# A change to a kernel

A Trainium2 kernel in raw Bass. Each change is traced through the code before it is run; then its result is given, and at the end why.

## The inputs

From the reference program:

~~~python
D_MODEL = 1024
BATCH = 1
SEQ = 1024
DEPTH = 1
SB_HEADS = 8
SB_HEAD_DIM = 64
SB_WIDTH = SB_HEADS * SB_HEAD_DIM
SB_QBLOCK = 128
DN_HEADS = 8
DN_KEY_DIM = 64
DN_VAL_DIM = 128
DN_QK_WIDTH = DN_HEADS * DN_KEY_DIM
DN_V_WIDTH = DN_HEADS * DN_VAL_DIM
DN_CONV_CH = 2 * DN_QK_WIDTH + DN_V_WIDTH
DN_CONV_WIDTH = 4
DN_CHUNK = 64
D_FF = 2816
FFN_CONV_WIDTH = 3
NORM_EPS = 1e-6
L2_EPS = 1e-6
IN_SIZES = (3 * SB_WIDTH, DN_CONV_CH, DN_V_WIDTH, DN_HEADS, DN_HEADS, 2 * D_MODEL)
IN_WIDTH = int(sum(IN_SIZES))
IN_SPLITS = tuple(int(s) for s in np.cumsum(IN_SIZES)[:-1])
kernel_name = "hybrid_stickbreak_gdn_convffn_block"
_drawn_inputs = setup_inputs
def setup_inputs(seed: int = 0) -> dict:
    key = jax.random.key(seed)
    ks = jax.random.split(key, 24)
    f32 = jnp.float32
    nrm = lambda k, shape, fan_in: jax.random.normal(k, shape, f32) * (fan_in ** -0.5)
    gain = lambda k, shape: 1.0 + 0.02 * jax.random.normal(k, shape, f32)
    x = jax.random.normal(ks[0], (BATCH, SEQ, D_MODEL), f32)
    c = jax.random.normal(ks[1], (BATCH, D_MODEL), f32)
    w_ada = nrm(ks[2], (DEPTH, D_MODEL, 6 * D_MODEL), D_MODEL)
    b_ada = 0.02 * jax.random.normal(ks[3], (DEPTH, 6 * D_MODEL), f32)
    norm1_w = gain(ks[4], (DEPTH, D_MODEL))
    w_in = nrm(ks[5], (DEPTH, D_MODEL, IN_WIDTH), D_MODEL)
    dn_conv_w = nrm(ks[6], (DEPTH, DN_CONV_WIDTH, DN_CONV_CH), DN_CONV_WIDTH)
    dn_A_log = jnp.log(jax.random.uniform(ks[7], (DEPTH, DN_HEADS), f32, 1.0, 16.0))
    dt = jnp.exp(jax.random.uniform(ks[8], (DEPTH, DN_HEADS), f32, jnp.log(0.001), jnp.log(0.1)))
    dn_dt_bias = dt + jnp.log(-jnp.expm1(-dt))
    dn_norm_w = gain(ks[9], (DEPTH, DN_VAL_DIM))
    w_proj_sb = nrm(ks[10], (DEPTH, SB_WIDTH, D_MODEL), SB_WIDTH)
    w_proj_dn = nrm(ks[11], (DEPTH, DN_V_WIDTH, D_MODEL), DN_V_WIDTH)
    w_out = nrm(ks[12], (DEPTH, D_MODEL, D_MODEL), D_MODEL)
    norm2_w = gain(ks[13], (DEPTH, D_MODEL))
    w_ffn_in = nrm(ks[14], (DEPTH, D_MODEL, 2 * D_FF), D_MODEL)
    ffn_conv_w = nrm(ks[15], (DEPTH, FFN_CONV_WIDTH, 2 * D_FF), FFN_CONV_WIDTH)
    ffn_conv_b = 0.02 * jax.random.normal(ks[16], (DEPTH, 2 * D_FF), f32)
    w_ffn_out = nrm(ks[17], (DEPTH, D_FF, D_MODEL), D_FF)
    final_norm_w = gain(ks[18], (D_MODEL,))
    return {"x": x, "c": c, "w_ada": w_ada, "b_ada": b_ada, "norm1_w": norm1_w, "w_in": w_in,
            "dn_conv_w": dn_conv_w, "dn_A_log": dn_A_log, "dn_dt_bias": dn_dt_bias,
            "dn_norm_w": dn_norm_w, "w_proj_sb": w_proj_sb, "w_proj_dn": w_proj_dn, "w_out": w_out,
            "norm2_w": norm2_w, "w_ffn_in": w_ffn_in, "ffn_conv_w": ffn_conv_w,
            "ffn_conv_b": ffn_conv_b, "w_ffn_out": w_ffn_out, "final_norm_w": final_norm_w}
def setup_inputs(seed=0):
    import zlib
    import numpy as np
    out = dict(_drawn_inputs(seed))
    spreads = {}
    factors = {'norm1_w': 4.805,
     'dn_norm_w': 8.0,
     'norm2_w': 12.351,
     'ffn_conv_b': 15.165,
     'final_norm_w': 8.489}
    for name, (base, spread) in spreads.items():
        noise = np.random.default_rng([zlib.crc32(name.encode()), seed]).standard_normal(out[name].shape)
        drawn = base * np.exp(spread * noise) if base else spread * noise
        out[name] = __import__('jax').numpy.asarray(drawn.astype(out[name].dtype))
    for name, factor in factors.items():
        out[name] = (out[name] * factor).astype(out[name].dtype)
    return out
~~~

## The kernel

This version passes the check below. Parts that the changes do not touch are left out, as marked.

~~~python
import concourse.bass as bass
from concourse import mybir
from contextlib import ExitStack
F32 = mybir.dt.float32
F32R = mybir.dt.float32r
BF16 = mybir.dt.bfloat16
ALU = mybir.AluOpType
ACT = mybir.ActivationFunctionType
AX = mybir.AxisListType
P = 128
D = 1024
S = 1024
KD = D // P
HALF = 512
EPS = 1e-6
HEADS = 8
N_PROJ = 53
B_DN, B_Z, B_SB, B_GATE = 1, 17, 25, 37
W_EXTRA = 4
BLK = KD * P + W_EXTRA
D_FF = 2816
KF = D_FF // P
NEG = -1e30
C_IDENT, C_ONES, C_ONES64, C_INCL, C_STRICT, C_SEL = 0, 128, 256, 384, 512, 640
# ... lines 25 to 28 left out
def three(hi_w, lo_w, hi_x, lo_x):
    return ((hi_w, hi_x), (hi_w, lo_x), (lo_w, hi_x))
def as_f32(ap):
    return ap.bitcast(F32)
class Scope:
    def __init__(self, nc, name, side="left"):
        self.nc, self.name, self.side, self.stack = nc, name, side, ExitStack()
        self.signals = []
    def sb(self, name, shape, dt=F32):
        return self.stack.enter_context(self.nc.sbuf_tensor(f"{self.name}_{name}", shape, dt, side=self.side))
    def ps(self, name, shape, dt=F32):
        return self.stack.enter_context(self.nc.psum_tensor(f"{self.name}_ps_{name}", shape, dt))
    def sem(self, name):
        signal = self.stack.enter_context(self.nc.semaphore(f"{self.name}_{name}"))
        self.signals.append(signal)
        return signal
    def sems(self, name, n):
        return [self.sem(f"{name}{i}") for i in range(n)]
    def close(self):
        self.stack.close()
        for signal in self.signals:
            self.nc.sync.sem_clear(signal)
def project_a(nc, g, d):
    ph = Scope(nc, "pa")
    PIECE = 4
    xT = ph.sb("xT", [P, KD, S])
    wa, acc = ph.sb("wa", [P, 2, PIECE, D]), ph.sb("acc", [P, 2, D])
    sq, std, rstd = ph.sb("sq", [P, 2, S]), ph.sb("std", [P, S]), ph.sb("rstd", [P, S])
    hf = ph.sb("hf", [P, 2, S])
    c_in = ph.sb("c_in", [P, KD])
    raw = ph.sb("raw", [P, 2, BLK])
    w_hi = ph.sb("w_hi", [P, 2, KD, P], F32R)
    w_lo = ph.sb("w_lo", [P, 2, KD, P], F32R)
    taps = ph.sb("taps", [P, 2, W_EXTRA])
    stage = ph.sb("stage", [P, 2, S])
    ps = [ph.ps(f"s{i}", [P, S]) for i in range(2)]
    ps_ss, ps_mod = ph.ps("ss", [P, S]), ph.ps("mod", [P, 3 * KD])
    ld_small, ld_c, ld_x, ld_a = ph.sem("ld_small"), ph.sem("ld_c"), ph.sems("ld_x", KD), ph.sems("ld_a", 2)
    ld, st = ph.sems("ld", 2), ph.sems("st", 2)
    c_done, acc_free, acc_done, eps_set = (ph.sem(n) for n in ("c_done", "acc_free", "acc_done", "eps_set"))
    sq_done, ss_done, std_done, rstd_done = (ph.sem(n) for n in ("sq_done", "ss_done", "std_done", "rstd_done"))
    mod_done, step, xn_done = (ph.sem(n) for n in ("mod_done", "step", "xn_done"))
    act_h, dve_h, hh_done, hl_done = (ph.sem(n) for n in ("act_h", "dve_h", "hh_done", "hl_done"))
    hi_done, lo_done, mm_done, out_done = (ph.sem(n) for n in ("hi_done", "lo_done", "mm_done", "out_done"))
    scaled, conv = ph.sem("scaled"), ph.sem("conv")
    block = ph.stack.enter_context(nc.Block())
# ... lines 75 to 84 left out
        def block_io(j, s, load=True):
# ... lines 86 to 117 left out
        def split(j, s):
            n = 2 * j + s
            act.wait_ge(ld[s], 16 * (j + 1))
            if not (isinstance(n, int) and n < 2):
                act.wait_ge(mm_done, n - 1)
            act.activation(w_hi[:, s], raw[:, s, 0:KD * P].rearrange("p (k m) -> p k m", k=KD), ACT.Copy)\
               .then_inc(hi_done, 1)
# ... lines 125 to 166 left out
        def low(j, s):
            n = 2 * j + s
            pool.wait_ge(hi_done, n + 1)
            if not (isinstance(n, int) and n < 2):
                pool.wait_ge(out_done, n - 1)
            pool.tensor_tensor(w_lo[:, s], raw[:, s, 0:KD * P].rearrange("p (k m) -> p k m", k=KD),
                               as_f32(w_hi[:, s]), ALU.subtract)
            pool.tensor_copy(taps[:, s], raw[:, s, KD * P:BLK]).then_inc(lo_done, 1)
# ... lines 175 to 247 left out
        def product(n, s, first=False):
            pe.wait_ge(lo_done, n + 1)
            if not first:
                pe.wait_ge(out_done, n - 1)
            for k in range(KD):
                if isinstance(n, int) and n == 0:
                    pe.wait_ge(hl_done, k + 1)
                hi, lo = w_hi[:, s, k], w_lo[:, s, k]
                for i, (w, x) in enumerate(three(hi, lo, g.h_hi[:, k], g.h_lo[:, k])):
                    for t in range(2):
                        mm = pe.matmul(ps[s][:, t * HALF:(t + 1) * HALF], w, x[:, t * HALF:(t + 1) * HALF],
                                       start=k == 0 and i == 0, stop=k == KD - 1 and i == 2)
            mm.then_inc(mm_done, 1)
# ... lines 261 to 284 left out
def stick(nc, g, d):
    ph = Scope(nc, "stick")
    PAIRS, TILES, UNITS = HEADS // 2, S // P, 16
# ... lines 288 to 302 left out
    ld_qk, ld_v, st = ph.sem("ld_qk"), ph.sem("ld_v"), ph.sems("st", 2)
    setup, high_done, low_done, bf_done = (ph.sem(n) for n in ("setup", "high_done", "low_done", "bf_done"))
    z_done, rest_done, beta_done, scan_done, w_done = (ph.sem(n) for n in ("z_done", "rest_done", "beta_done", "scan_done", "w_done"))
    t_done, hi_done, lo_done, av_done, o_done = (ph.sem(n) for n in ("t_done", "hi_done", "lo_done", "av_done", "o_done"))
    block = ph.stack.enter_context(nc.Block())
# ... lines 308 to 329 left out
        def load(p):
            for raw, b in ((q_raw, B_SB + p), (k_raw, B_SB + PAIRS + p)):
                for h in range(2):
                    for copy in range(2):
                        sp.dma_start(raw[copy * 64:copy * 64 + 64, h], d["proj"][b][h * 64:h * 64 + 64]).then_inc(ld_qk, 16)
            sp.dma_start(v_raw[:], d["proj"][B_SB + 2 * PAIRS + p]).then_inc(ld_v, 16)
# ... lines 336 to 409 left out
    def _(pool):
        pool.memset(as_f32(v_hi[:, 0]), 0.0).then_inc(setup, 1)
        pool.memset(as_f32(v_lo[:, 0]), 0.0).then_inc(setup, 1)
        pool.memset(rest[:, :, S:S + 1], 1.0).then_inc(setup, 1)
        for n in range(ALL):
            s, o = n % SLOTS, start(n)
            pool.wait_ge(beta_done, n + 1)
            pool.wait_ge(scan_done, n + 1)
            if n < 1:
                pool.wait_ge(setup, 3)
            pool.tensor_tensor(beta[:, s, o:S], beta[:, s, o:S], rest[:, s, o + 1:S + 1], ALU.mult)\
                .then_inc(w_done, 1)
            if n == 0:
                pool.memset(as_f32(v_hi[:, 1]), 0.0).then_inc(setup, 1)
            if n == 1:
                pool.memset(as_f32(v_lo[:, 1]), 0.0).then_inc(setup, 1)
# ... lines 426 to 449 left out
        def low(n):
            h, t0 = where(n)[1], n % 4 * P
            for no, j0, w in group_tiles(n):
                dve.wait_ge(hi_done, no + 1)
                dve.tensor_tensor(a_lo[:, h, j0:j0 + w, t0:t0 + P], ps_t[no % 2][:, 0:w],
                                  as_f32(a_hi[:, h, j0:j0 + w, t0:t0 + P]), ALU.subtract).then_inc(lo_done, 1)
# ... lines 456 to 534 left out
TILES = S // P
# ... lines 536 to 542 left out
        for _, (n, q) in zip(range(count), ticks):
# ... lines 544 to 636 left out
def project_b(nc, g, d):
    ph = Scope(nc, "pb")
# ... lines 639 to 641 left out
    raw = ph.sb("raw", [P, 2, KD * P])
    w_hi = ph.sb("w_hi", [P, 2, KD, P], F32R)
    w_lo = ph.sb("w_lo", [P, 2, KD, P], F32R)
    stage = ph.sb("stage", [P, 2, HALF])
    ps = [ph.ps(f"s{i}", [P, HALF]) for i in range(2)]
    ld, st = ph.sems("ld", 2), ph.sems("st", 2)
    hi_done, lo_done, mm_done, out_done = (ph.sem(n) for n in ("hi_done", "lo_done", "mm_done", "out_done"))
# ... lines 649 to 655 left out
    def area(first, pattern=None, count=1, **dims):
        cols = arena[:, int(first * S):int((first + count) * S)]
# ... lines 658 to 662 left out
    XR, RING = 4, 4
    x = area(0, "p (s n) -> p s n", count=XR, s=XR)
    sq = area(4, "p (s n) -> p s n", count=2, s=2)
# ... lines 666 to 671 left out
    part, part_late = area(20), area(21)
# ... lines 673 to 685 left out
    ss, std, rstd = ph.sb("ss", [P, HEADS]), ph.sb("std", [P, HEADS]), ph.sb("rstd", [P, HEADS])
# ... lines 687 to 695 left out
    ld_x, st_r = ph.sems("ld_x", XR), ph.sems("st_r", RING)
    sq_done, ss_done, norm_done, rn_done, n_done = (ph.sem(n) for n in ("sq_done", "ss_done", "norm_done", "rn_done", "n_done"))
    bc_done, kt_done, vt_done, b_used, c_used, ring_full = (
        ph.sem(n) for n in ("bc_done", "kt_done", "vt_done", "b_used", "c_used", "ring_full"))
    gu_done, diff_done, exp_done, mask_done, prod_done, tile_done = (
        ph.sem(n) for n in ("gu_done", "diff_done", "exp_done", "mask_done", "prod_done", "tile_done"))
# ... lines 702 to 706 left out
    o_done, o_copied, sum_done, std_done, rstd_done, on_done = (
        ph.sem(n) for n in ("o_done", "o_copied", "sum_done", "std_done", "rstd_done", "on_done"))
    block = ph.stack.enter_context(nc.Block())
# ... lines 710 to 771 left out
        for dst, src in ((rows["b"], ab[0:HEADS]), (rows["a"], ab[HEADS:2 * HEADS]),
                         (beta_sys[:], ab[0:HEADS].rearrange("h (c i) -> (h c) i", i=CHUNK)), (rows["reset"], d["reset"])):
# ... lines 774 to 842 left out
        def split(n):
            act.wait_ge(ld[n % 2], 16 * (n // 2 + 1))
            if n >= 2:
                act.wait_ge(mm_done, 2 * (n - 1))
            act.activation(w_hi[:, n % 2], raw[:, n % 2].rearrange("p (k m) -> p k m", k=KD), ACT.Copy)\
               .then_inc(hi_done, 1)
# ... lines 849 to 942 left out
        def low(n):
            pool.wait_ge(hi_done, n + 1)
            pool.tensor_tensor(w_lo[:, n % 2], raw[:, n % 2].rearrange("p (k m) -> p k m", k=KD),
                               as_f32(w_hi[:, n % 2]), ALU.subtract).then_inc(lo_done, 1)
# ... lines 947 to 1168 left out
    def _(pe):
# ... lines 1170 to 1183 left out
        for kind, *index in ORDER:
# ... lines 1185 to 1244 left out
            elif kind == "weights":
# ... lines 1246 to 1251 left out
                cols = slice(t * P, (t + 1) * P)
# ... lines 1253 to 1310 left out
            elif kind == "write":
                n, = index
                t, c = n // 2, n % 2
                frm = slice(c * CHUNK, (c + 1) * CHUNK)
                pe.wait_ge(vn_done, n + 1)
                for h in range(HEADS):
                    half = slice(h % 2 * DK, h % 2 * DK + DK)
# ... lines 1318 to 1323 left out
                                       start=False, stop=True, skip_group_check=True)
                    mm.then_inc(o_done, 1)
    ph.close()
def merge(nc, g, d):
    ph = Scope(nc, "merge")
    KA, KB = HEADS // 2, KD
# ... lines 1330 to 1340 stand in the diff
    @block.sync
    def _(sp):
        def load_w(m):
            if m >= 2:
                sp.wait_ge(lo_done, m - 1)
            sp.dma_start(raw[:, m % 2], d["w_merge"][m]).then_inc(ld[m % 2], 16)
        def load_gates(m):
            if m >= 2:
                sp.wait_ge(out_done, m - 1)
            for i in range(2):
# ... lines 1351 to 1360 stand in the diff
        for m in range(2, KD):
            load_w(m)
            load_gates(m)
    @block.scalar
    def _(act):
        def split(m):
            act.wait_ge(ld[m % 2], 16 * (m // 2 + 1))
            if m >= 2:
                act.wait_ge(mm_done, m - 1)
# ... lines 1370 to 1377 stand in the diff
    def _(pool):
        def low(m):
            pool.wait_ge(hi_done, m + 1)
            pool.tensor_tensor(w_lo[:, m % 2].rearrange("p k n -> p (k n)"), raw[:, m % 2],
                               as_f32(w_hi[:, m % 2].rearrange("p k n -> p (k n)")), ALU.subtract).then_inc(lo_done, 1)
        low(0)
# ... lines 1384 to 1399 stand in the diff
            for i in range(2):
                gate = gates[:, m % 2, i]
                dve.tensor_tensor(gate, ps[m % 2][i][:], gate, ALU.mult).then_inc(part_done, 1)
    @block.tensor
    def _(pe):
        for m in range(KD):
            s = m % 2
            pe.wait_ge(lo_done, m + 1)
            if m >= 2:
                pe.wait_ge(part_done, 2 * (m - 1))
            for k in range(K):
                if m == 0:
                    pe.wait_ge(ol_done, k + 1)
                branch, first, last = (0, 0, KA - 1) if k < KA else (1, KA, K - 1)
                for i, (w, x) in enumerate(three(w_hi[:, s, k], w_lo[:, s, k], o_hi[:, k], o_lo[:, k])):
                    for t in range(2):
                        cols = slice(t * HALF, (t + 1) * HALF)
                        mm = pe.matmul(ps[s][branch][:, cols], w, x[:, cols], start=k == first and i == 0,
# ... lines 1418 to 1556 stand in the diff
            act.wait_ge(ld[s], 16 * j + 16)
            if not first:
                act.wait_ge(mm_done, 2 * j + s - 1)
            act.activation(w_hi[:, s], raw[:, s, 0:KD * P].rearrange("p (k m) -> p k m", k=KD), ACT.Copy)\
               .then_inc(hi_done, 1)
# ... lines 1562 to 1634 stand in the diff
    MB = 4
    W = MB * P
    raw = ph.sb("raw", [P, 2, W])
    w_hi, w_lo = ph.sb("w_hi", [P, 2, W], F32R), ph.sb("w_lo", [P, 2, W], F32R)
    y_hi, y_lo = ph.sb("y_hi", [P, 2, S], F32R), ph.sb("y_lo", [P, 2, S], F32R)
    x3 = ph.sb("x3", [P, KD, S])
    sq, total, rstd = ph.sb("sq", [P, S]), ph.sb("total", [P, S]), ph.sb("rstd", [P, S])
    ps = [ph.ps(f"m{m}", [P, S]) for m in range(MB)]
    ld, ld_x, st = ph.sems("ld", 2), ph.sem("ld_x"), ph.sem("st")
    wh_done, wl_done, yh_done, yl_done, mm_done, last_done, x3_done = (
        ph.sem(n) for n in ("wh_done", "wl_done", "yh_done", "yl_done", "mm_done", "last_done", "x3_done"))
    sq_done, add_done, ss_done, std_done, rstd_done, out_done = (
        ph.sem(n) for n in ("sq_done", "add_done", "ss_done", "std_done", "rstd_done", "out_done"))
    block = ph.stack.enter_context(nc.Block())
    STEPS = 2 * KF
    @block.sync
    def _(sp):
        w = d["w_down"].rearrange("g k p n -> (g k) p n")
        def load(n, s):
            src = w[n] if isinstance(n, int) else w[bass.ds(n, 1)].rearrange("o p n -> p (o n)")
            sp.dma_start(raw[:, s], src).then_inc(ld[s], 16)
        load(0, 0)
        load(1, 1)
        sp.dma_start(x3[:], d["x2"].rearrange("m p n -> p m n")).then_inc(ld_x, 16)
        with sp.Fori(0, KF - 1) as j:
            for s in range(2):
                sp.wait_ge(wl_done, 2 * j + s + 1)
                load(2 * j + s + 2, s)
        for m in range(KD):
            sp.wait_ge(out_done, m + 1)
            sp.dma_start(d["out"][m], x3[:, m]).then_inc(st, 16)
        sp.wait_ge(st, 16 * KD)
    @block.scalar
    def _(act):
        def split(n, s, y_n, read=None):
            act.wait_ge(ld[s], 8 * (n - s) + 16)
            if read:
                act.wait_ge(*read)
            act.activation(w_hi[:, s], raw[:, s], ACT.Copy).then_inc(wh_done, 1)
            act.activation(y_hi[:, s:s + 1], g.y[:, bass.ds(y_n, 1)], ACT.Copy).then_inc(yh_done, 1)
        def square(m):
            act.wait_ge(x3_done, m + 1)
            if m:
                act.wait_ge(add_done, m + 1)
            act.activation(sq[:], x3[:, m], ACT.Square).then_inc(sq_done, 1)
        split(0, 0, 0)
        split(1, 1, 1)
        with act.Fori(1, KF // 2) as j:
            for s in range(2):
                split(2 * j + s, s, 2 * j + s, (mm_done, 2 * j + s - 1))
        split(KF, 0, 0, (mm_done, KF - 1))
        split(KF + 1, 1, 1, (last_done, MB))
        with act.Fori(KF // 2 + 1, KF) as j:
            for s in range(2):
                split(2 * j + s, s, 2 * j + s - KF, (mm_done, 2 * j + s - 2))
        for m in range(KD):
            square(m)
        act.wait_ge(ss_done, 1)
        act.activation(sq[:], ps[0][:], ACT.Sqrt, scale=1.0 / D, bias=g.eps[:]).then_inc(std_done, 1)
    @block.gpsimd
    def _(pool):
        pool.memset(total[:], 0.0).then_inc(add_done, 1)
        with pool.Fori(0, KF) as j:
            for s in range(2):
                pool.wait_ge(wh_done, 2 * j + s + 1)
                pool.tensor_tensor(w_lo[:, s], raw[:, s], as_f32(w_hi[:, s]), ALU.subtract).then_inc(wl_done, 1)
        for m in range(KD):
            pool.wait_ge(sq_done, m + 1)
            pool.wait_ge(add_done, m + 1)
            pool.tensor_tensor(total[:], total[:], sq[:], ALU.add).then_inc(add_done, 1)
    @block.vector
    def _(dve):
        def low(n, s, y_n):
            dve.wait_ge(yh_done, n + 1)
            dve.tensor_tensor(y_lo[:, s:s + 1], g.y[:, bass.ds(y_n, 1)], as_f32(y_hi[:, s:s + 1]), ALU.subtract)\
               .then_inc(yl_done, 1)
        def residual(grp):
            for m in range(MB):
                n = grp * MB + m
                dve.wait_ge(last_done, n + 1)
                if n == 0:
                    dve.wait_ge(ld_x, 16)
                dve.scalar_tensor_tensor(x3[:, n], ps[m][:], g.mod[:, 5 * KD + n:5 * KD + n + 1], x3[:, n],
                                         ALU.mult, ALU.add).then_inc(x3_done, 1)
        with dve.Fori(0, KF // 2) as j:
            for s in range(2):
                low(2 * j + s, s, 2 * j + s)
        low(KF, 0, 0)
        residual(0)
        low(KF + 1, 1, 1)
        with dve.Fori(KF // 2 + 1, KF) as j:
            for s in range(2):
                low(2 * j + s, s, 2 * j + s - KF)
        residual(1)
        dve.wait_ge(std_done, 1)
        dve.reciprocal(rstd[:], sq[:]).then_inc(rstd_done, 1)
        dve.wait_ge(rstd_done, 1)
        for m in range(KD):
            dve.scalar_tensor_tensor(x3[:, m], x3[:, m], g.small["norms"][:, 2 * KD + m:2 * KD + m + 1], rstd[:],
                                     ALU.mult, ALU.mult).then_inc(out_done, 1)
    @block.tensor
    def _(pe):
        def step(n, s, grp, first=False, last=False):
            pe.wait_ge(wl_done, n + 1)
            pe.wait_ge(yl_done, n + 1)
            for m in range(MB):
                if first and grp:
                    pe.wait_ge(x3_done, m + 1)
                cut = slice(m * P, (m + 1) * P)
                for i, (w, x) in enumerate(three(w_hi[:, s, cut], w_lo[:, s, cut], y_hi[:, s], y_lo[:, s])):
                    for t in range(2):
                        cols = slice(t * HALF, (t + 1) * HALF)
                        mm = pe.matmul(ps[m][:, cols], w, x[:, cols], start=first and i == 0, stop=last and i == 2)
# ... lines 1748 to 1761 left out
        for t in range(2):
            cols = slice(t * HALF, (t + 1) * HALF)
# ... lines 1764 to 1775 left out
def build(nc, d):
    with ExitStack() as stack:
        sb = lambda name, shape, dt=F32: stack.enter_context(nc.sbuf_tensor(name, shape, dt))
        g = Shared()
        g.const = sb("const", [P, C_RESET])
        g.eps = sb("eps", [P, 1])
        g.c_act = sb("c_act", [P, KD])
        g.mod = sb("mod", [P, 6 * KD])
        g.small = {"b_ada": sb("b_ada", [P, 6 * KD]), "norms": sb("norms", [P, 3 * KD]),
                   "dn_norm": sb("dn_norm", [P, 1]), "dn_head": sb("dn_head", [HEADS, 2])}
        def hidden(scope, n):
            g.h_hi = scope.sb(f"{n}_hi", [P, KD, S], F32R)
            g.h_lo = scope.sb(f"{n}_lo", [P, KD, S], F32R)
        scope = Scope(nc, "h1")
        hidden(scope, "h1")
        project_a(nc, g, d)
# ... lines 1792 to 1807 stand in the diff
def constants():
    import numpy as np
    t = np.zeros((P, C_END), np.float32)
    i, j = np.arange(P)[:, None], np.arange(P)[None]
    chunk = i // 64 == j // 64
    t[:, C_IDENT:C_IDENT + P] = i == j
    t[:, C_ONES:C_ONES + P] = 1
# ... lines 1815 to 1824 left out
def kernel(x, c, w_ada, b_ada, norm1_w, w_in, dn_conv_w, dn_A_log, dn_dt_bias, dn_norm_w,
# ... lines 1826 to 1832 left out
    def blocks(w, cols, extra=None, pad=0):
        out = []
        for b, c0 in enumerate(cols):
            part = w[:, c0:c0 + P].reshape(-1, P, P).transpose(1, 0, 2).reshape(P, -1)
# ... lines 1837 to 1839 left out
    sb, ab = 12 * P, 36 * P
    cols = [ab] + [sb + b * P for b in range(24)] + [b * P for b in range(12)] + [ab + 16 + b * P for b in range(16)]
    conv = np.asarray(dn_conv_w)[0].T.reshape(16, P, W_EXTRA)
# ... lines 1843 to 1877 left out
~~~

## The check

Each version is built for the chip and then run in the instruction-level simulator with its race detector on. The run must end, and the outputs must be finite and agree with the reference within bounds. A version can fail by a data race, a semaphore race, a deadlock, NaN or inf, wrong values, a read of memory that it has not written, or a refusal by the build. The simulator fills memory that was never written with NaN and refuses most reads of bytes that still belong to an earlier tile.

## Change 1, to the kernel above

~~~diff
--- before.py
+++ after.py
@@ -1330,11 +1330,12 @@
     K = KA + KB
     raw = ph.sb("raw", [P, 2, K * P])
     w_hi, w_lo = ph.sb("w_hi", [P, 2, K, P], F32R), ph.sb("w_lo", [P, 2, K, P], F32R)
-    o_raw = ph.sb("o_raw", [P, 2, S])
+    OR = 4
+    o_raw = ph.sb("o_raw", [P, OR, S])
     o_hi, o_lo = ph.sb("o_hi", [P, K, S], F32R), ph.sb("o_lo", [P, K, S], F32R)
     gates = ph.sb("gates", [P, 2, 2, S])
     ps = [[ph.ps(f"s{s}_{i}", [P, S]) for i in range(2)] for s in range(2)]
-    ld, ld_g, ld_o = ph.sems("ld", 2), ph.sems("ld_g", 2), ph.sems("ld_o", 2)
+    ld, ld_g, ld_o = ph.sems("ld", 2), ph.sems("ld_g", 2), ph.sems("ld_o", OR)
     oh_done, ol_done, hi_done, lo_done, mm_done, part_done, out_done = (
         ph.sem(n) for n in ("oh_done", "ol_done", "hi_done", "lo_done", "mm_done", "part_done", "out_done"))
     block = ph.stack.enter_context(nc.Block())
@@ -1351,10 +1352,10 @@
                 sp.dma_start(gates[:, m % 2, i], d["proj"][B_GATE + i * KD + m]).then_inc(ld_g[m % 2], 16)
         load_w(0)
         for k in range(K):
-            if k >= 2:
-                sp.wait_ge(ol_done, k - 1)
+            if k >= OR:
+                sp.wait_ge(ol_done, k - OR + 1)
             src = d["o_a"][k] if k < KA else d["o_b"][k - KA]
-            sp.dma_start(o_raw[:, k % 2], src).then_inc(ld_o[k % 2], 16)
+            sp.dma_start(o_raw[:, k % OR], src).then_inc(ld_o[k % OR], 16)
         load_w(1)
         load_gates(0)
         load_gates(1)
@@ -1370,8 +1371,8 @@
             act.activation(w_hi[:, m % 2].rearrange("p k n -> p (k n)"), raw[:, m % 2], ACT.Copy).then_inc(hi_done, 1)
         split(0)
         for k in range(K):
-            act.wait_ge(ld_o[k % 2], 16 * (k // 2 + 1))
-            act.activation(o_hi[:, k], o_raw[:, k % 2], ACT.Copy).then_inc(oh_done, 1)
+            act.wait_ge(ld_o[k % OR], 16 * (k // OR + 1))
+            act.activation(o_hi[:, k], o_raw[:, k % OR], ACT.Copy).then_inc(oh_done, 1)
         for m in range(1, KD):
             split(m)
     @block.gpsimd
@@ -1384,16 +1385,16 @@
         for m in range(1, KD):
             low(m)
             pool.wait_ge(part_done, 2 * m)
-            pool.tensor_tensor(g.merged[:, m - 1], gates[:, (m - 1) % 2, 0], gates[:, (m - 1) % 2, 1], ALU.add)\
+            pool.tensor_tensor(g.y[:, m - 1], gates[:, (m - 1) % 2, 0], gates[:, (m - 1) % 2, 1], ALU.add)\
                 .then_inc(out_done, 1)
         pool.wait_ge(part_done, 2 * KD)
-        pool.tensor_tensor(g.merged[:, KD - 1], gates[:, (KD - 1) % 2, 0], gates[:, (KD - 1) % 2, 1], ALU.add)\
+        pool.tensor_tensor(g.y[:, KD - 1], gates[:, (KD - 1) % 2, 0], gates[:, (KD - 1) % 2, 1], ALU.add)\
             .then_inc(out_done, 1)
     @block.vector
     def _(dve):
         for k in range(K):
             dve.wait_ge(oh_done, k + 1)
-            dve.tensor_tensor(o_lo[:, k], o_raw[:, k % 2], as_f32(o_hi[:, k]), ALU.subtract).then_inc(ol_done, 1)
+            dve.tensor_tensor(o_lo[:, k], o_raw[:, k % OR], as_f32(o_hi[:, k]), ALU.subtract).then_inc(ol_done, 1)
         for m in range(KD):
             dve.wait_ge(mm_done, m + 1)
             dve.wait_ge(ld_g[m % 2], 32 * (m // 2 + 1))
@@ -1418,139 +1419,51 @@
                                        stop=k == last and i == 2)
             mm.then_inc(mm_done, 1)
     ph.close()
-def output(nc, g, d):
-    ph = Scope(nc, "out")
-    raw = ph.sb("raw", [P, 2, KD * P])
-    w_hi, w_lo = ph.sb("w_hi", [P, 2, KD, P], F32R), ph.sb("w_lo", [P, 2, KD, P], F32R)
-    hi, lo = g.h_hi, g.h_lo
-    x2 = ph.sb("x2", [P, KD, S])
-    sq, total = ph.sb("sq", [P, S]), ph.sb("total", [P, S])
-    hf = ph.sb("hf", [P, 2, S])
-    ps = [ph.ps(f"s{s}", [P, S]) for s in range(2)]
-    ps_ss = ph.ps("ss", [P, S])
-    ld, ld_x, st = ph.sems("ld", 2), ph.sems("ld_x", KD), ph.sem("st")
-    mh_done, ml_done, hi_done, lo_done, mm_done, x2_done = (
-        ph.sem(n) for n in ("mh_done", "ml_done", "hi_done", "lo_done", "mm_done", "x2_done"))
-    sq_done, add_done, ss_done, std_done, rstd_done = (
-        ph.sem(n) for n in ("sq_done", "add_done", "ss_done", "std_done", "rstd_done"))
-    xn_done, h_done, hh_done, hl_done = (ph.sem(n) for n in ("xn_done", "h_done", "hh_done", "hl_done"))
-    block = ph.stack.enter_context(nc.Block())
-    @block.sync
-    def _(sp):
-        for m in range(KD):
-            if m >= 2:
-                sp.wait_ge(lo_done, m - 1)
-            sp.dma_start(raw[:, m % 2], d["w_out"][m]).then_inc(ld[m % 2], 16)
-            sp.dma_start(x2[:, m], d["xT"][m]).then_inc(ld_x[m], 16)
-        for m in range(KD):
-            sp.wait_ge(x2_done, m + 1)
-            sp.dma_start(d["x2"][m], x2[:, m]).then_inc(st, 16)
-        sp.wait_ge(st, 16 * KD)
-    @block.scalar
-    def _(act):
-        def split(m):
-            act.wait_ge(ld[m % 2], 16 * (m // 2 + 1))
-            if m >= 2:
-                act.wait_ge(mm_done, m - 1)
-            act.activation(w_hi[:, m % 2].rearrange("p k n -> p (k n)"), raw[:, m % 2], ACT.Copy).then_inc(hi_done, 1)
-        split(0)
-        for k in range(KD):
-            act.activation(hi[:, k], g.merged[:, k], ACT.Copy).then_inc(mh_done, 1)
-        for m in range(KD):
-            if m + 1 < KD:
-                split(m + 1)
-            act.wait_ge(x2_done, m + 1)
-            if m:
-                act.wait_ge(add_done, m + 1)
-            act.activation(sq[:], x2[:, m], ACT.Square).then_inc(sq_done, 1)
-        act.wait_ge(ss_done, 1)
-        act.activation(sq[:], ps_ss[:], ACT.Sqrt, scale=1.0 / D, bias=g.eps[:]).then_inc(std_done, 1)
-        for k in range(KD):
-            act.wait_ge(xn_done, k + 1)
-            if k >= 2:
-                act.wait_ge(hl_done, k - 1)
-            act.activation(hf[:, k % 2], hf[:, k % 2], ACT.Identity, scale=g.mod[:, 4 * KD + k:4 * KD + k + 1],
-                           bias=g.mod[:, 3 * KD + k:3 * KD + k + 1]).then_inc(h_done, 1)
-            act.wait_ge(h_done, k + 1)
-            act.activation(g.h_hi[:, k], hf[:, k % 2], ACT.Copy).then_inc(hh_done, 1)
-    @block.gpsimd
-    def _(pool):
-        def low(m):
-            pool.wait_ge(hi_done, m + 1)
-            pool.tensor_tensor(w_lo[:, m % 2].rearrange("p k n -> p (k n)"), raw[:, m % 2],
-                               as_f32(w_hi[:, m % 2].rearrange("p k n -> p (k n)")), ALU.subtract).then_inc(lo_done, 1)
-        pool.memset(total[:], 0.0).then_inc(add_done, 1)
-        low(0)
-        for m in range(KD):
-            if m + 1 < KD:
-                low(m + 1)
-            pool.wait_ge(sq_done, m + 1)
-            pool.wait_ge(add_done, m + 1)
-            pool.tensor_tensor(total[:], total[:], sq[:], ALU.add).then_inc(add_done, 1)
-        pool.wait_ge(rstd_done, 1)
-        for k in range(KD):
-            if k >= 2:
-                pool.wait_ge(hl_done, k - 1)
-            pool.tensor_tensor(hf[:, k % 2], x2[:, k], total[:], ALU.mult).then_inc(xn_done, 1)
-    @block.vector
-    def _(dve):
-        for k in range(KD):
-            dve.wait_ge(mh_done, k + 1)
-            dve.tensor_tensor(lo[:, k], g.merged[:, k], as_f32(hi[:, k]), ALU.subtract).then_inc(ml_done, 1)
-        for m in range(KD):
-            dve.wait_ge(mm_done, m + 1)
-            dve.wait_ge(ld_x[m], 16)
-            dve.scalar_tensor_tensor(x2[:, m], ps[m % 2][:], g.mod[:, 2 * KD + m:2 * KD + m + 1], x2[:, m],
-                                     ALU.mult, ALU.add).then_inc(x2_done, 1)
-        dve.wait_ge(std_done, 1)
-        dve.reciprocal(total[:], sq[:]).then_inc(rstd_done, 1)
-        for k in range(KD):
-            dve.wait_ge(hh_done, k + 1)
-            dve.tensor_tensor(g.h_lo[:, k], hf[:, k % 2], as_f32(g.h_hi[:, k]), ALU.subtract).then_inc(hl_done, 1)
-    @block.tensor
-    def _(pe):
-        for m in range(KD):
-            s = m % 2
-            pe.wait_ge(lo_done, m + 1)
-            if m >= 2:
-                pe.wait_ge(x2_done, m - 1)
-            for k in range(KD):
-                if m == 0:
-                    pe.wait_ge(ml_done, k + 1)
-                for i, (w, x) in enumerate(three(w_hi[:, s, k], w_lo[:, s, k], hi[:, k], lo[:, k])):
-                    for t in range(2):
-                        cols = slice(t * HALF, (t + 1) * HALF)
-                        mm = pe.matmul(ps[s][:, cols], w, x[:, cols], start=k == 0 and i == 0,
-                                       stop=k == KD - 1 and i == 2)
-            mm.then_inc(mm_done, 1)
-        pe.wait_ge(add_done, KD + 1)
-        for t in range(2):
-            cols = slice(t * HALF, (t + 1) * HALF)
-            mm = pe.matmul(ps_ss[:, cols], g.const[:, C_ONES:C_ONES + P], total[:, cols], start=True, stop=True)
-        mm.then_inc(ss_done, 1)
-    ph.close()
-def ffn_up(nc, g, d):
+def output_and_up(nc, g, d):
     ph = Scope(nc, "up")
     raw = ph.sb("raw", [P, 2, BLK])
     w_hi, w_lo = ph.sb("w_hi", [P, 2, KD, P], F32R), ph.sb("w_lo", [P, 2, KD, P], F32R)
     taps = ph.sb("taps", [P, 2, W_EXTRA])
     u = ph.sb("u", [P, 2, S])
+    hi, lo = g.h_hi, g.h_lo
+    merged = g.y[:, 0:KD]
+    x2, xn = g.y[:, KD:2 * KD], g.y[:, 2 * KD:2 * KD + 3]
+    sq, total = g.y[:, 2 * KD + 3], g.y[:, 2 * KD + 4]
     ps = [ph.ps(f"s{s}", [P, S]) for s in range(2)]
-    ld = ph.sems("ld", 2)
+    ps_ss = ph.ps("ss", [P, S])
+    ld, ld_x, st = ph.sems("ld", 2), ph.sems("ld_x", KD), ph.sem("st")
+    mh_done, ml_done, x2_done, scaled_x = (ph.sem(n) for n in ("mh_done", "ml_done", "x2_done", "scaled_x"))
+    sq_done, add_done, ss_done, std_done, rstd_done = (
+        ph.sem(n) for n in ("sq_done", "add_done", "ss_done", "std_done", "rstd_done"))
+    xn_pool, xn_dve, hh_done, hl_done = (ph.sem(n) for n in ("xn_pool", "xn_dve", "hh_done", "hl_done"))
     hi_done, lo_done, mm_done, scaled, conv, gate_done, y_done = (
         ph.sem(n) for n in ("hi_done", "lo_done", "mm_done", "scaled", "conv", "gate_done", "y_done"))
     block = ph.stack.enter_context(nc.Block())
+    J0, J1 = KD // 2, KD // 2 + KF
+    ON_DVE = (0, 3, 6)
+    def normalised(k):
+        return (xn_dve, ON_DVE.index(k) + 1) if k in ON_DVE else (xn_pool, k - sum(j < k for j in ON_DVE) + 1)
     @block.sync
     def _(sp):
         def load(n, s):
-            src = d["w_up"][n] if isinstance(n, int) else d["w_up"][bass.ds(n, 1)].rearrange("o p n -> p (o n)")
+            src = d["w_up"][n - KD] if isinstance(n, int) else d["w_up"][bass.ds(n - KD, 1)].rearrange("o p n -> p (o n)")
             sp.dma_start(raw[:, s], src).then_inc(ld[s], 16)
-        load(0, 0)
-        load(1, 1)
-        with sp.Fori(0, KF - 1) as j:
+        for m in range(KD):
+            if m >= 2:
+                sp.wait_ge(lo_done, m - 1)
+            sp.dma_start(raw[:, m % 2, 0:KD * P], d["w_out"][m]).then_inc(ld[m % 2], 16)
+            sp.dma_start(x2[:, m], d["xT"][m]).then_inc(ld_x[m], 16)
+        for s in range(2):
+            sp.wait_ge(lo_done, KD - 1 + s)
+            load(KD + s, s)
+        for m in range(KD):
+            sp.wait_ge(x2_done, m + 1)
+            sp.dma_start(d["x2"][m], x2[:, m]).then_inc(st, 16)
+        with sp.Fori(J0, J1 - 1) as j:
             for s in range(2):
                 sp.wait_ge(lo_done, 2 * j + s + 1)
                 load(2 * j + s + 2, s)
+        sp.wait_ge(st, 16 * KD)
     @block.scalar
     def _(act):
         def split(j, s, first=False):
@@ -1562,73 +1475,157 @@
         def scale(j, s, first=False):
             act.wait_ge(mm_done, 2 * j + s + 1)
             if not first:
-                act.wait_ge(y_done, j)
+                act.wait_ge(y_done, j - J0)
             act.activation(u[:, s], ps[s][:], ACT.Identity, scale=taps[:, s, 2:3], bias=taps[:, s, 3:4])\
                .then_inc(scaled, 1)
         def silu(j):
-            act.wait_ge(conv, 4 * j + 2)
+            act.wait_ge(conv, 4 * (j - J0) + 2)
             act.activation(u[:, 0], u[:, 0], ACT.Silu).then_inc(gate_done, 1)
         split(0, 0, True)
-        split(0, 1, True)
-        scale(0, 0, True)
-        split(1, 0)
-        silu(0)
-        scale(0, 1, True)
-        with act.Fori(1, KF - 1) as j:
+        for k in range(KD):
+            act.activation(hi[:, k], merged[:, k], ACT.Copy).then_inc(mh_done, 1)
+        for m in range(KD):
+            if m + 1 < KD:
+                split((m + 1) // 2, (m + 1) % 2, m == 0)
+            act.wait_ge(x2_done, m + 1)
+            if m:
+                act.wait_ge(add_done, m + 1)
+            act.activation(sq, x2[:, m], ACT.Square).then_inc(sq_done, 1)
+        split(J0, 0)
+        act.wait_ge(ss_done, 1)
+        act.activation(sq, ps_ss[:], ACT.Sqrt, scale=1.0 / D, bias=g.eps[:]).then_inc(std_done, 1)
+        act.wait_ge(st, 16 * KD)
+        for k in range(KD):
+            act.activation(x2[:, k], x2[:, k], ACT.Copy, scale=g.mod[:, 4 * KD + k:4 * KD + k + 1]).then_inc(scaled_x, 1)
+            if k == KD - 1:
+                split(J0, 1)
+            if k >= 3:
+                high_h2 = k - 3
+                act.wait_ge(*normalised(high_h2))
+                act.activation(hi[:, high_h2], xn[:, high_h2 % 3], ACT.Identity, bias=g.mod[:, 3 * KD + high_h2:3 * KD + high_h2 + 1])\
+                   .then_inc(hh_done, 1)
+        for k in range(KD - 3, KD):
+            act.wait_ge(*normalised(k))
+            act.activation(hi[:, k], xn[:, k % 3], ACT.Identity, bias=g.mod[:, 3 * KD + k:3 * KD + k + 1])\
+               .then_inc(hh_done, 1)
+        scale(J0, 0, True)
+        split(J0 + 1, 0)
+        silu(J0)
+        scale(J0, 1, True)
+        with act.Fori(J0 + 1, J1 - 1) as j:
             split(j, 1)
             scale(j, 0)
             split(j + 1, 0)
             silu(j)
             scale(j, 1)
-        split(KF - 1, 1)
-        scale(KF - 1, 0)
-        silu(KF - 1)
-        scale(KF - 1, 1)
+        split(J1 - 1, 1)
+        scale(J1 - 1, 0)
+        silu(J1 - 1)
+        scale(J1 - 1, 1)
     @block.gpsimd
     def _(pool):
-        def low(j, s, first=False):
-            pool.wait_ge(hi_done, 2 * j + s + 1)
-            if not first:
-                pool.wait_ge(conv, 4 * (j - 1) + 2 * s + 2)
+        def low(j, s):
             pool.tensor_tensor(w_lo[:, s], raw[:, s, 0:KD * P].rearrange("p (k m) -> p k m", k=KD),
                                as_f32(w_hi[:, s]), ALU.subtract)
             pool.tensor_copy(taps[:, s], raw[:, s, KD * P:BLK]).then_inc(lo_done, 1)
-        low(0, 0, True)
-        low(0, 1, True)
-        with pool.Fori(1, KF) as j:
-            low(j, 0)
-            low(j, 1)
+        def low_out(m):
+            pool.wait_ge(hi_done, m + 1)
+            pool.tensor_tensor(w_lo[:, m % 2], raw[:, m % 2, 0:KD * P].rearrange("p (k m) -> p k m", k=KD),
+                               as_f32(w_hi[:, m % 2]), ALU.subtract).then_inc(lo_done, 1)
+        pool.memset(total, 0.0).then_inc(add_done, 1)
+        low_out(0)
+        for m in range(KD):
+            if m + 1 < KD:
+                low_out(m + 1)
+            if m < KD - 1:
+                pool.wait_ge(sq_done, m + 1)
+                pool.wait_ge(add_done, m + 1)
+                pool.tensor_tensor(total, total, sq, ALU.add).then_inc(add_done, 1)
+        pool.wait_ge(hi_done, KD + 1)
+        low(J0, 0)
+        pool.wait_ge(rstd_done, 1)
+        for k in range(KD):
+            if k in ON_DVE:
+                continue
+            if k >= 3:
+                pool.wait_ge(hl_done, k - 2)
+            pool.wait_ge(scaled_x, k + 1)
+            pool.tensor_tensor(xn[:, k % 3], x2[:, k], total, ALU.mult).then_inc(xn_pool, 1)
+        pool.wait_ge(hi_done, KD + 2)
+        low(J0, 1)
+        with pool.Fori(J0 + 1, J1) as j:
+            for s in range(2):
+                pool.wait_ge(hi_done, 2 * j + s + 1)
+                pool.wait_ge(conv, 4 * (j - J0 - 1) + 2 * s + 2)
+                low(j, s)
     @block.vector
     def _(dve):
-        with dve.Fori(0, KF) as j:
+        for k in range(KD):
+            dve.wait_ge(mh_done, k + 1)
+            dve.tensor_tensor(lo[:, k], merged[:, k], as_f32(hi[:, k]), ALU.subtract).then_inc(ml_done, 1)
+        for m in range(KD):
+            dve.wait_ge(mm_done, m + 1)
+            dve.wait_ge(ld_x[m], 16)
+            dve.scalar_tensor_tensor(x2[:, m], ps[m % 2][:], g.mod[:, 2 * KD + m:2 * KD + m + 1], x2[:, m],
+                                     ALU.mult, ALU.add).then_inc(x2_done, 1)
+        dve.wait_ge(std_done, 1)
+        dve.reciprocal(total, sq).then_inc(rstd_done, 1)
+        dve.wait_ge(rstd_done, 1)
+        def normalise(k):
+            if k >= 3:
+                dve.wait_ge(hl_done, k - 2)
+            dve.wait_ge(scaled_x, k + 1)
+            dve.tensor_tensor(xn[:, k % 3], x2[:, k], total, ALU.mult).then_inc(xn_dve, 1)
+        normalise(0)
+        for k in range(KD):
+            dve.wait_ge(hh_done, k + 1)
+            dve.scalar_tensor_tensor(lo[:, k], xn[:, k % 3], g.mod[:, 3 * KD + k:3 * KD + k + 1], as_f32(hi[:, k]),
+                                     ALU.add, ALU.subtract).then_inc(hl_done, 1)
+            if k + 3 in ON_DVE:
+                normalise(k + 3)
+        with dve.Fori(J0, J1) as j:
             for s in range(2):
-                dve.wait_ge(scaled, 2 * j + s + 1)
+                dve.wait_ge(scaled, 2 * (j - J0) + s + 1)
                 for back in (1, 2):
                     if back == 2:
-                        dve.wait_ge(conv, 4 * j + 2 * s + 1)
+                        dve.wait_ge(conv, 4 * (j - J0) + 2 * s + 1)
                     dve.scalar_tensor_tensor(u[:, s, back:S], ps[s][:, 0:S - back], taps[:, s, 2 - back:3 - back],
                                              u[:, s, back:S], ALU.mult, ALU.add).then_inc(conv, 1)
-            dve.wait_ge(conv, 4 * j + 4)
-            dve.wait_ge(gate_done, j + 1)
-            dve.tensor_tensor(g.y[:, bass.ds(j, 1)], u[:, 0:1], u[:, 1:2], ALU.mult).then_inc(y_done, 1)
+            dve.wait_ge(conv, 4 * (j - J0) + 4)
+            dve.wait_ge(gate_done, j - J0 + 1)
+            dve.tensor_tensor(g.y[:, bass.ds(j - J0, 1)], u[:, 0:1], u[:, 1:2], ALU.mult).then_inc(y_done, 1)
     @block.tensor
     def _(pe):
-        def product(j, s, first=False):
-            pe.wait_ge(lo_done, 2 * j + s + 1)
-            if not first:
-                pe.wait_ge(conv, 4 * (j - 1) + 2 * s + 2)
+        def product(n, s, ready=None):
             for k in range(KD):
+                if ready is not None:
+                    pe.wait_ge(ready, k + 1)
                 for i, (w, x) in enumerate(three(w_hi[:, s, k], w_lo[:, s, k], g.h_hi[:, k], g.h_lo[:, k])):
                     for t in range(2):
                         cols = slice(t * HALF, (t + 1) * HALF)
                         mm = pe.matmul(ps[s][:, cols], w, x[:, cols], start=k == 0 and i == 0,
                                        stop=k == KD - 1 and i == 2)
             mm.then_inc(mm_done, 1)
-        product(0, 0, True)
-        product(0, 1, True)
-        with pe.Fori(1, KF) as j:
-            product(j, 0)
-            product(j, 1)
+        for m in range(KD):
+            pe.wait_ge(lo_done, m + 1)
+            if m >= 2:
+                pe.wait_ge(x2_done, m - 1)
+            product(m, m % 2, ml_done if m == 0 else None)
+        for i, (part, ready) in enumerate(((total, add_done), (sq, sq_done))):
+            pe.wait_ge(ready, KD)
+            for t in range(2):
+                cols = slice(t * HALF, (t + 1) * HALF)
+                mm = pe.matmul(ps_ss[:, cols], g.const[:, C_ONES:C_ONES + P], part[:, cols], start=i == 0, stop=i == 1)
+        mm.then_inc(ss_done, 1)
+        for s in range(2):
+            pe.wait_ge(lo_done, KD + s + 1)
+            pe.wait_ge(x2_done, KD - 1 + s)
+            product(KD + s, s, hl_done if s == 0 else None)
+        with pe.Fori(J0 + 1, J1) as j:
+            for s in range(2):
+                pe.wait_ge(lo_done, 2 * j + s + 1)
+                pe.wait_ge(conv, 4 * (j - J0 - 1) + 2 * s + 2)
+                product(2 * j + s, s)
     ph.close()
 def ffn_down(nc, g, d):
     ph = Scope(nc, "down")
@@ -1792,16 +1789,15 @@
         project_b(nc, g, d)
         scope.close()
         stick(nc, g, d)
-        merged = Scope(nc, "merged")
-        g.merged = merged.sb("merged", [P, KD, S])
+        mlp = Scope(nc, "mlp")
+        g.y = mlp.sb("y", [P, KD, S])
         merge(nc, g, d)
+        mlp.close()
+        mlp = Scope(nc, "mlp_y")
+        g.y = mlp.sb("y", [P, KF, S])
         h2 = Scope(nc, "h2", side="right")
         hidden(h2, "h2")
-        output(nc, g, d)
-        merged.close()
-        mlp = Scope(nc, "mlp")
-        g.y = mlp.sb("y", [P, KF, S])
-        ffn_up(nc, g, d)
+        output_and_up(nc, g, d)
         h2.close()
         ffn_down(nc, g, d)
         mlp.close()
~~~

### Trace

1. Hunks, in order.
 - Merge head: `o_raw` grows from 2 to `OR = 4` slots, and `ld_o` from 2 to 4 semaphores.
 - Merge sync, scalar and vector: slot index `k % OR`, count `k // OR + 1`, reuse wait `ol_done, k - OR + 1`.
 - Merge pool: the result goes to `g.y[:, m - 1]` instead of `g.merged`.
 - `output` and `ffn_up` become `output_and_up`. `merged`, `x2`, `xn`, `sq` and `total` are views of `g.y`. `raw`, `w_hi`, `w_lo`, `ps` and the counters `hi_done`, `lo_done`, `mm_done` run through both halves. `ps_ss` adds two banks. Loops run from `J0 = 4` to `J1 = 26`.
 - `build`: scope `mlp` holds `y` [P, 8, S] for `merge` and is closed. Scope `mlp_y` then allocates a new `y` [P, 22, S], followed by `h2` on the right.

2. Merge ring. For k=0..3 there is no wait. k=4 waits `ol_done` 1, so `o_lo[0]` has been made from slot 0, and that subtract itself waited `oh_done` 1, so ScalarE's read is over too. k=11 waits 8, which covers k=7, the last user of slot 3. ScalarE at k=11 waits `ld_o[3]` for 48, and the third load there (3, 7, 11) gives 48. Each slot has its own semaphore and one DMA in flight. The ring closes.

3. Space in merge. `raw`, `w_hi`, `w_lo` take 3 × 12288 = 36864 bytes; `o_raw` 16384; `o_hi` and `o_lo` 98304; `gates` 16384; `y` 32768. The sum is 200704. The small globals other than `const` add 768 + 768 + 384 + 32 + 4 + 4 + 8 = 1968, giving 202672. Against about 208 KiB, `const` may take about 10320 bytes, or 2580 columns. `C_RESET` is in a left-out part, so the total cannot be finished; nothing printed shows an overflow. A 22-block `y` here would add 57344 bytes and could not fit, which is why `build` uses two allocations.

4. Space in the new phase. `raw` 8224, the two weight halves 16384, `taps` 32, `u` 8192, `y` 90112 and `h2` 65536 total 188480, below merge. PSUM is three [P, S] fp32 tensors, six banks of eight.

5. The first reads of `merged`. In `output_and_up`, `merged = g.y[:, 0:KD]`, and ScalarE runs `act.activation(hi[:, k], merged[:, k], ACT.Copy)`; VectorE reads the same in `lo[:, k], merged[:, k]`. Who writes those bytes?
 - Within the function, the only writer of blocks 0..7 of `g.y` is `dve.tensor_tensor(g.y[:, bass.ds(j - J0, 1)], ...)`, near the end of each FFN trip. That is after the reads.
 - Pool's writes in `merge` go to the `g.y` of that moment, the tensor `mlp_y` of scope `mlp`.
 - `mlp.close()` frees that tensor through the ExitStack. `g.y = mlp.sb("y", [P, KF, S])` in scope `mlp_y` is another tensor, named `mlp_y_y`, and nothing copies into it.

6. Could the address rescue it? Both tensors are on the left side, directly above the globals, and `ph.close()` in `merge` precedes, so the second probably starts at the byte where the first started. The values would then physically be the merge output. However, the check refuses most reads of bytes that still belong to an earlier tile. At the first Copy, blocks 0..7 carry what the freed tensor wrote, and the new tensor has had no write there. The names do not clash (`mlp_y`, `mlp_y_y`), so the build gives no earlier stop. The read of `merged[:, 0]` is the suspect access and no printed line closes it.

7. Output-half counters. `split((m+1)//2, (m+1)%2, m == 0)` gives n=1 without an `mm_done` wait; n=2 waits `ld[0]` 32 and `mm_done` 1; n=7 waits `ld[1]` 64 and `mm_done` 6. `split(J0, 0)` is n=8: `ld[0]` 80 (four w_out loads plus one w_up) and `mm_done` 7, the last reader of slot 0 being m=6. `load(KD, 0)` waits `lo_done` 7, so raw slot 0 is free. These agree.

8. Sum of squares. `add_done` is 1 from the memset and rises to 8 after adding m=0..6. ScalarE's square at m=7 waits 8, so the sixth sum has been read out of `sq`. PE waits `add_done` 8 and `sq_done` 8, then accumulates `total` and `sq` into `ps_ss` with start on i=0 and stop on i=1. The two halves t lie in separate banks, so one half's start does not clear the other's bits, consistent with the Trainium skill's PSUM page on the zero region. The total is complete.

9. Normalisation. ScalarE waits `st` 128, the sum of all eight stores, before it overwrites `x2` in place, so no partial count can pass. `normalised` gives VectorE counts 1, 2, 3 for k=0, 3, 6 and Pool counts 1, 2, 3, 4, 5 for k=1, 2, 4, 5, 7. Slot reuse for k=3 waits `hl_done` 1; k=7 waits 5, which is k=4 in slot 1. ScalarE's read of a slot precedes `hh_done`, which the `lo` subtract awaits. Is there a cycle? ScalarE at k=3 issues `scaled_x` 4 before awaiting k=0, and `split(J0, 1)` needs `mm_done` 8, already reached before `ss_done`. No cycle appears.

10. Overwrites of `h_hi`. The h2 values land in `hi` after `rstd_done`, which follows `ss_done`. PE matmuls complete in program order per the Trainium skill's tensor engine page, so every output product has read the old `hi` and `lo`. This closes.

11. FFN trips. At j=4, VectorE waits `scaled` 1 and `conv` up to 4 and writes block 0. At j=5, PE waits `conv` 2 before slot 0. At j=25, `load` has already stopped at n=51, block 43 of 44. Block 8 (`x2[0]`) is overwritten at j=12 and block 20 (`total`) at j=24, both long after `hl_done` 8, which is behind all their readers. `ffn_down` reads the same `g.y` that remains open, so that hand-over is sound.

12. Operands. Pool touches SBUF only. VectorE takes at most one PSUM tensor. The Copy with a per-partition `scale` matches the activation page's pointer operand, though the Trainium skill does not say whether the builder restricts Copy.

13. Weighing. The schedule, counters and slots hold throughout. The one open access is ScalarE's first `merged[:, 0]` read, made on every schedule through a tensor allocated after `merge` and never written at those blocks. The forecast is a refused read of another allocation's bytes (or, if they were refilled, NaN). A pass remains possible only if the simulator judges by address alone and both tensors share a start.

Verdict before the run: it reads memory that it has not written, or goes out of bounds (chance of passing: 30 in 100).

### Result

The version read memory that it had not written, or went out of bounds.

~~~text
RuntimeError: Attempt to read data for sbuf tensor mlp_y_y (id: 70) accessed memory that's potentially conflicting with
  - mlp_y (line 38, 
~~~

## Trying a fix

Steps 5 and 6 found this fault. `mlp_y_y` (id 70) is their second `y`, read through `merged`; `mlp_y`, with line 38 before the message is cut, is the closed first one. A repair can keep the merge result in a tensor that stays open.

~~~diff
--- before.py
+++ after.py
@@ -1386,8 +1386,8 @@
             low(m)
             pool.wait_ge(part_done, 2 * m)
-            pool.tensor_tensor(g.y[:, m - 1], gates[:, (m - 1) % 2, 0], gates[:, (m - 1) % 2, 1], ALU.add)\
+            pool.tensor_tensor(as_f32(g.h_lo[:, m - 1]), gates[:, (m - 1) % 2, 0], gates[:, (m - 1) % 2, 1], ALU.add)\
                 .then_inc(out_done, 1)
         pool.wait_ge(part_done, 2 * KD)
-        pool.tensor_tensor(g.y[:, KD - 1], gates[:, (KD - 1) % 2, 0], gates[:, (KD - 1) % 2, 1], ALU.add)\
+        pool.tensor_tensor(as_f32(g.h_lo[:, KD - 1]), gates[:, (KD - 1) % 2, 0], gates[:, (KD - 1) % 2, 1], ALU.add)\
             .then_inc(out_done, 1)
     @block.vector
@@ -1427,5 +1427,4 @@
     u = ph.sb("u", [P, 2, S])
     hi, lo = g.h_hi, g.h_lo
-    merged = g.y[:, 0:KD]
     x2, xn = g.y[:, KD:2 * KD], g.y[:, 2 * KD:2 * KD + 3]
     sq, total = g.y[:, 2 * KD + 3], g.y[:, 2 * KD + 4]
@@ -1484,5 +1483,5 @@
         split(0, 0, True)
         for k in range(KD):
-            act.activation(hi[:, k], merged[:, k], ACT.Copy).then_inc(mh_done, 1)
+            act.activation(hi[:, k], as_f32(lo[:, k]), ACT.Copy).then_inc(mh_done, 1)
         for m in range(KD):
             if m + 1 < KD:
@@ -1563,5 +1562,5 @@
         for k in range(KD):
             dve.wait_ge(mh_done, k + 1)
-            dve.tensor_tensor(lo[:, k], merged[:, k], as_f32(hi[:, k]), ALU.subtract).then_inc(ml_done, 1)
+            dve.tensor_tensor(lo[:, k], as_f32(lo[:, k]), as_f32(hi[:, k]), ALU.subtract).then_inc(ml_done, 1)
         for m in range(KD):
             dve.wait_ge(mm_done, m + 1)
@@ -1790,12 +1789,10 @@
         scope.close()
         stick(nc, g, d)
+        h2 = Scope(nc, "h2", side="right")
+        g.h_lo = h2.sb("h2_lo", [P, KD, S], F32R)
+        merge(nc, g, d)
         mlp = Scope(nc, "mlp")
-        g.y = mlp.sb("y", [P, KD, S])
-        merge(nc, g, d)
-        mlp.close()
-        mlp = Scope(nc, "mlp_y")
         g.y = mlp.sb("y", [P, KF, S])
-        h2 = Scope(nc, "h2", side="right")
-        hidden(h2, "h2")
+        g.h_hi = h2.sb("h2_hi", [P, KD, S], F32R)
         output_and_up(nc, g, d)
         h2.close()
~~~

The merge result now lies in `h2_lo`, which stays open from `merge` through `output_and_up`. ScalarE reads block k before `mh_done`, and VectorE replaces it in place only after waiting for that count. Merge still sums to 200704 bytes and the next phase to 188480. The new risks are the fp32 view of an F32R tensor and the split allocation on the right. Steps 7 to 11 hold on a recount, so a hidden second fault weighs little. Chance of passing: 86 in 100.

The patched version was refused by the build.

~~~text
DOES NOT COMPILE: [INTERNAL_ERROR] [NCC_INLA001] Unhandled exception with message: === BIR verification failed ===
Reason: Instruction output is consumed by FP32r matmult I-10085 but is not rounded to FP32r
Instruction: I-8929
Opcode: TensorTensor
Instruction Source: (TensorTensor: I-8929)Source Kernel "kernel:"File "kernel.py",line 1388
Output index: 0
Argument AP:
Access Pattern: [[8192,128],[1,1024]]
Offset: 0
Memory Location: {h2_h2_lo}@SB<0,196576>(128x32768)#Internal DebugInfo: <h2_h2_lo||[128, 8, 1024]>
~~~

### A second try, on top of the first

The message is a new one, from the build before any simulation; the first cause stands untested, and the patch fell short. Pool's add in `merge`, line 1388, writes block 0 of `h2_h2_lo` (8192 elements per partition, 1024 written) through `as_f32`. The FP32r matmul I-10085 consumes that tensor, and the verifier wants its writer to round, although VectorE rewrites the block first. Rounding in the add would lose the low part. The merge result therefore needs plain fp32 storage. Keeping 32768 bytes more beside 188480 gives 221248, above about 208 KiB. After `merge` closes, though, the result and the full `y` need only 122880. So `g.merged` lives on the right, `carry` copies it into blocks 0 to 7 of the lasting `y`, and it closes before `h2` opens.

~~~diff
--- before.py
+++ after.py
@@ -1386,8 +1386,8 @@
             low(m)
             pool.wait_ge(part_done, 2 * m)
-            pool.tensor_tensor(as_f32(g.h_lo[:, m - 1]), gates[:, (m - 1) % 2, 0], gates[:, (m - 1) % 2, 1], ALU.add)\
+            pool.tensor_tensor(g.merged[:, m - 1], gates[:, (m - 1) % 2, 0], gates[:, (m - 1) % 2, 1], ALU.add)\
                 .then_inc(out_done, 1)
         pool.wait_ge(part_done, 2 * KD)
-        pool.tensor_tensor(as_f32(g.h_lo[:, KD - 1]), gates[:, (KD - 1) % 2, 0], gates[:, (KD - 1) % 2, 1], ALU.add)\
+        pool.tensor_tensor(g.merged[:, KD - 1], gates[:, (KD - 1) % 2, 0], gates[:, (KD - 1) % 2, 1], ALU.add)\
             .then_inc(out_done, 1)
     @block.vector
@@ -1420,4 +1420,18 @@
             mm.then_inc(mm_done, 1)
     ph.close()
+def carry(nc, g):
+    ph = Scope(nc, "carry")
+    done = ph.sem("done")
+    block = ph.stack.enter_context(nc.Block())
+    @block.vector
+    def _(dve):
+        for k in range(KD):
+            dve.tensor_copy(g.y[:, k], g.merged[:, k]).then_inc(done, 1)
+        dve.wait_ge(done, KD)
+    for other in (block.sync, block.scalar, block.gpsimd, block.tensor):
+        @other
+        def _(engine):
+            engine.wait_ge(done, KD)
+    ph.close()
 def output_and_up(nc, g, d):
     ph = Scope(nc, "up")
@@ -1427,4 +1441,5 @@
     u = ph.sb("u", [P, 2, S])
     hi, lo = g.h_hi, g.h_lo
+    merged = g.y[:, 0:KD]
     x2, xn = g.y[:, KD:2 * KD], g.y[:, 2 * KD:2 * KD + 3]
     sq, total = g.y[:, 2 * KD + 3], g.y[:, 2 * KD + 4]
@@ -1483,5 +1498,5 @@
         split(0, 0, True)
         for k in range(KD):
-            act.activation(hi[:, k], as_f32(lo[:, k]), ACT.Copy).then_inc(mh_done, 1)
+            act.activation(hi[:, k], merged[:, k], ACT.Copy).then_inc(mh_done, 1)
         for m in range(KD):
             if m + 1 < KD:
@@ -1562,5 +1577,5 @@
         for k in range(KD):
             dve.wait_ge(mh_done, k + 1)
-            dve.tensor_tensor(lo[:, k], as_f32(lo[:, k]), as_f32(hi[:, k]), ALU.subtract).then_inc(ml_done, 1)
+            dve.tensor_tensor(lo[:, k], merged[:, k], as_f32(hi[:, k]), ALU.subtract).then_inc(ml_done, 1)
         for m in range(KD):
             dve.wait_ge(mm_done, m + 1)
@@ -1789,10 +1804,13 @@
         scope.close()
         stick(nc, g, d)
-        h2 = Scope(nc, "h2", side="right")
-        g.h_lo = h2.sb("h2_lo", [P, KD, S], F32R)
+        kept = Scope(nc, "kept", side="right")
+        g.merged = kept.sb("merged", [P, KD, S])
         merge(nc, g, d)
         mlp = Scope(nc, "mlp")
         g.y = mlp.sb("y", [P, KF, S])
-        g.h_hi = h2.sb("h2_hi", [P, KD, S], F32R)
+        carry(nc, g)
+        kept.close()
+        h2 = Scope(nc, "h2", side="right")
+        hidden(h2, "h2")
         output_and_up(nc, g, d)
         h2.close()
~~~

The first Copy now reads blocks of the same open `y` that `carry` filled, and both F32R tensors get only F32R writes again. Merge stays at 200704 bytes and the next phase at 188480. Every engine waits for `done` at 8, VectorE included, so the clear follows all eight copies. The new risks are the extra block between phases and a fault in the FFN half that neither run has reached; the recount of its counters found none. Chance of passing: 86 in 100.

The patched version passed the check.

The run confirms that `merged` reads an open, written `y`, and it carried the counters through the FFN half; the patched version was not run on a chip. The patch cures the lifetime fault and adds a block of eight copies; the four extra engines' waits were not tested alone. "Steps 7 to 11 hold on a recount" is false: step 8 miscounts a sum. 212992 is no limit on addresses: `h2_h2_lo` ended at 229344.

## Why change 1 failed

The deciding rule comes from the check text: most reads may not touch bytes that still belong to an earlier tensor. Before the change `g.merged` sat in scope `merged`, closed only after `output`. The first try met another rule, of the build: it refused an unrounded `tensor_tensor` result in a tensor that an FP32r matmul reads, although VectorE rewrites the block first. The kernel's zero memsets through `as_f32(v_hi[:, 0])` were not refused.

On a chip (not run) the checker alone likely objects: block k lies at k × 4096 bytes in both shapes, so equal starts, which are not printed, would keep the sums.

The trace in hindsight. The forecast was right, by the real cause. Steps 5 and 6 decided it.

Step 3 is false in "768 + 768 + 384 + 32 + 4 + 4 + 8 = 1968": [P, 48] fp32 takes 192 bytes and [P, 24] takes 96, so the sum is 528. Hence 201232 in place of 202672, and about 11760 bytes or 2940 columns left for `const` under its budget, in place of 10320 and 2580. Its conclusion stands. The build's message places `h2_h2_lo` at 196576 with 32768 bytes, so addresses above 212992 are in use, and where the reserved bytes lie is not printed.

Step 8 is false in "the sixth sum has been read": `add_done` 8 is the memset and seven additions, so it is the seventh, m=6.

The result settles step 6's address doubt: the check goes by tensor, not by address alone. The patched version keeps the Copy with a per-partition `scale`, so its pass settles step 12 for builder and simulator. Step 3 rested on the left-out `C_RESET`; step 6 guessed the placement.

To carry over. When a change closes a scope and allocates a new tensor for data that a later phase reads, even under the same Python attribute, check for each first read that the tensor object itself was written since its allocation; values left by a freed tensor at the same address do not count for most reads under this checker.
